# A change to a kernel

A Trainium2 kernel in raw Bass. Each change is traced through the code before it is run; then its result is given, and at the end why.

## The inputs

From the reference program:

~~~python
D_MODEL = 2048
BATCH = 1
SEQ = 512
DEPTH = 2
ROPE_THETA = 10000.0
ROPE_DIM = 64
Q_BLOCK = 128
NORM_EPS = 1e-6
NEG_INF = -1e30
DA_HEADS = 4
DA_QK_DIM = 64
DA_V_DIM = 128
DA_WIDTH = DA_HEADS * DA_V_DIM
DA_SUBLN_EPS = 1e-5
SW_HEADS = 16
SW_KV_HEADS = 2
SW_HEAD_DIM = 64
SW_WINDOW = 128
SW_WIDTH = SW_HEADS * SW_HEAD_DIM
SW_KV_WIDTH = SW_KV_HEADS * SW_HEAD_DIM
MLA_HEADS = 4
MLA_NOPE_DIM = 128
MLA_ROPE_DIM = 64
MLA_V_DIM = 128
MLA_Q_RANK = 512
MLA_KV_RANK = 512
MLA_WIDTH = MLA_HEADS * MLA_V_DIM
D_MIX = DA_WIDTH + SW_WIDTH + MLA_WIDTH
IN_SPLITS = (
    2 * DA_HEADS * DA_QK_DIM, 2 * DA_HEADS * DA_QK_DIM, DA_WIDTH, DA_WIDTH,
    SW_WIDTH, SW_KV_WIDTH, SW_KV_WIDTH, SW_WIDTH,
    MLA_Q_RANK, MLA_KV_RANK, MLA_ROPE_DIM, MLA_WIDTH,
)
D_IN = 5952
DEPTH_2 = 1
D_MIX_2 = D_MODEL
POOL_WIDTH = D_MIX_2 // 2
SSM_WIDTH = D_MIX_2 - POOL_WIDTH
POOL_WINDOWS = (2, 4, 8, 16)
N_POOL_GROUPS = len(POOL_WINDOWS)
POOL_GROUP = POOL_WIDTH // N_POOL_GROUPS
def setup_inputs(seed=0):
    out = dict(first_inputs(seed))
    for name, value in second_inputs(seed + 1).items():
        if name != "x":
            out[name + "_2"] = value
    return out
def setup_inputs(seed=0):
    import zlib
    import numpy as np
    out = dict(_drawn_inputs(seed))
    spreads = {}
    factors = {'diff_subln_w': 2.817,
     'sink_logits': 4.522,
     'mla_q_norm_w': 8.0,
     'mla_kv_norm_w': 8.0,
     'norm_gain_2': 8.0,
     'pool_scale_2': 23.295,
     'a_re_2': 64.0,
     'a_im_2': 62.968,
     'log_dt_2': 64.0,
     'b_re_2': 64.0,
     'b_im_2': 64.0,
     'c_re_2': 64.0,
     'c_im_2': 64.0,
     'final_gain_2': 7.711,
     'p_2': 8.0,
     'w_ple_2': 8.0,
     'w_ple_gate_2': 8.0}
    for name, (base, spread) in spreads.items():
        noise = np.random.default_rng([zlib.crc32(name.encode()), seed]).standard_normal(out[name].shape)
        drawn = base * np.exp(spread * noise) if base else spread * noise
        out[name] = __import__('jax').numpy.asarray(drawn.astype(out[name].dtype))
    for name, factor in factors.items():
        out[name] = (out[name] * factor).astype(out[name].dtype)
    return out
~~~

## The kernel

This version passes the check below. Parts that the changes do not touch are left out, as marked.

~~~python
from contextlib import ExitStack
import numpy as np
import concourse.bass as bass
from concourse import mybir
F32 = mybir.dt.float32
F32R = mybir.dt.float32r
BF16 = mybir.dt.bfloat16
I32 = mybir.dt.int32
ALU = mybir.AluOpType
ACT = mybir.ActivationFunctionType
AX = mybir.AxisListType.X
P = 128
T = 512
TT = T // P
D = 2048
KT = D // P
LAYERS = 2
RING = 4
# ... lines 19 to 28 left out
CHUNKS = T // 2
# ... lines 30 to 32 left out
CONST = {"ident": 0, "perm": 128, "mask": 256, "block": 512, "invf": 514, "icnt": 515, "end": 515 + 64}
# ... lines 34 to 36 left out
SSM_COLS = 3330
# ... lines 38 to 103 left out
class Chain:
    def __init__(self, eng, sem):
        self.eng, self.sem, self.n, self.i, self.per = eng, sem, 0, None, 0
    def link(self, ins):
        ins.then_inc(self.sem, 1)
        self.n += 1
        self.eng.wait_ge(self.sem, self.n if self.i is None else self.i * self.per + self.n)
    def mark(self, ins):
        ins.then_inc(self.sem, 1)
# ... lines 113 to 121 left out
def build_program(nc, x, positions, w_in, w_uq, w_ukv, w_out, p_2, w_in_2, w_pool_2, w_glu_2, w_out_2, w_ple_2,
                  w_ple_gate_2, params, ssm_params, consts, out):
    at, UNITS, ROUNDS = plan_units()
    with ExitStack() as ctx:
# ... lines 126 to 131 left out
        tiles = sb("tiles", [P, KT, T])
# ... lines 133 to 137 left out
        att = sb("att", [P, 9216])
# ... lines 139 to 141 left out
        cst = sb("cst", [P, CONST["end"]])
# ... lines 143 to 147 left out
        tiles_flat = tiles[:, :, :].rearrange("p k n -> p (k n)")
# ... lines 149 to 159 left out
        wide = att[:, 0:8192].rearrange("p (k n) -> p k n", k=KT)
# ... lines 161 to 176 left out
        ab_st = tiles_flat[:, 0:2048].rearrange("p (k r n) -> p k r n", k=8, r=2)
        ca_st = tiles_flat[:, 2048:4096].rearrange("p (k r n) -> p k r n", k=8, r=2)
        cb_st = cst[:, 256:512].rearrange("p (k n) -> p k n", k=8)
        gates_p = att[:, 4096:8192].rearrange("p (k n) -> p k n", k=8)
        tanh_s = [cos_t, sin_t]
# ... lines 182 to 191 stand in the diff
            return 2 + min(30, 30 * (m + 1) // STEPS)
        gemm_ps = ctx.enter_context(nc.psum_tensor("gemm_ps", [P, 2, T], F32))
# ... lines 194 to 196 left out
        x_dram = nc.dram_tensor("x_scratch", [P, KT, T], F32).ap()
        gate_dram = nc.dram_tensor("gate_scratch", [P, KT, T], F32).ap()
        raw_in = [sem(f"raw_in{i}") for i in range(RING)]
        whi_done = sem("whi_done")
        wlo_done = sem("wlo_done")
        mm_done = sem("mm_done")
        bank_taken = [sem("bank0_taken"), sem("bank1_taken")]
# ... lines 204 to 217 left out
        gates_in, x_back, x_out = sem("gates_in"), sem("x_back"), sem("x_out")
        xnew = sem("xnew")
# ... lines 220 to 226 left out
        ssm_in, ssm_tp, ssm_tpc = sem("ssm_in"), sem("ssm_tp"), sem("ssm_tpc")
# ... lines 228 to 237 left out
        for l in range(LAYERS):
            order += [f"cq{l}", f"ckv{l}", f"post{l}", f"x{l + 1}"]
        order += ["fin"]
        NORMS = {k: i for i, k in enumerate(order)}
# ... lines 242 to 246 left out
        def unit_end(key, units):
            return 2 * RING + 2 * (at[key][0] + units)
        ATT_ITEMS = 48
        FIRST = {"C": 0, "A": 16, "B": 32}
        SCALE = {"A": 64 ** -0.5, "B": 64 ** -0.5, "C": 192 ** -0.5}
# ... lines 252 to 259 stand in the diff
        for l in range(LAYERS):
            for key, t0 in (("cg", 12), ("ag", 0), ("bg0", 4), ("bg1", 8)):
                for r in range(2):
                    gate_rounds.append(at[(key, l)][1] + r)
# ... lines 264 to 267 left out
        def _(sp):
            def slot_free(u):
                sp.wait_ge(wlo_done, u + 1)
            def load(u, slot, dst, src, inc=32):
                sp.dma_start(dst, src).then_inc(raw_in[slot], inc)
            def wide_cols(key, w, col0, pairs):
                u0 = at[key][0]
                with sp.Fori(0, pairs) as i:
                    for j in range(4):
                        slot_free(u0 + i * 4 + j)
                        load(None, j, w_raw[:, j], w[:, j * UK:(j + 1) * UK, bass.ds(i * UC + col0, UC)])
            for l in range(LAYERS):
# ... lines 280 to 283 left out
                u0 = at[("ckr", l)][0]
                for j in range(4):
                    slot_free(u0 + j)
                    for half in range(2):
                        load(None, j, w_raw[:, j, :, half * 64:half * 64 + 64],
                             w[:, j * UK:(j + 1) * UK, C_KR:C_KR + 64], 16)
                u0 = at[("uq", l)][0]
# ... lines 291 to 302 left out
                u0 = at[("ukv", l)][0]
# ... lines 304 to 319 left out
            u0 = at[("wp", 0)][0]
            for g in range(4):
                slot_free(u0 + g)
                load(None, g, w_raw[:, g, 0:2], w_pool_2[0, g].rearrange("(k p) f -> p k f", p=P))
            wg = w_glu_2[0].rearrange("(k p) f -> p k f", p=P)
            u0 = at[("glu", 0)][0]
            with sp.Fori(0, 4) as i:
                for h in range(2):
                    for j in range(2):
                        slot_free(u0 + i * 4 + 2 * h + j)
                        for half in range(2):
                            load(None, 2 * h + j, w_raw[:, 2 * h + j, :, half * 128:half * 128 + 128],
                                 wg[:, j * UK:(j + 1) * UK, bass.ds(i * 256 + (h * 128 + 1024 - half * 1024), 128)], 16)
            wide_cols(("wo2", 0), w_out_2[0].rearrange("(k p) f -> p k f", p=P), 0, 8)
            wp = w_ple_2[0].rearrange("(k p) f -> p k f", p=P)
            u0 = at[("ple", 0)][0]
            with sp.Fori(0, 2) as i:
                for j in range(4):
                    slot_free(u0 + i * 4 + j)
                    load(None, j, w_raw[:, j, 0:2], wp[:, :, bass.ds(i * 1024 + j * 256, 256)])
            wide_cols(("pleg", 0), w_ple_gate_2[0].rearrange("(k p) f -> p k f", p=P), 0, 8)
            out_t = out[0].rearrange("(t p) d -> p t d", p=P)
            for c in range(4):
                sp.wait_ge(fin_ev, 4 * c + 4)
                sp.dma_start(out_t[:, :, c * 512:(c + 1) * 512], out_tok[:, :, c * 512:(c + 1) * 512]).then_inc(fin_out, 16)
            sp.wait_ge(fin_out, 64)
            sp.wait_ge(x_out, 16 * (LAYERS + 1))
            sp.wait_ge(gate_out, 16 * 8 * (LAYERS + 1))
        @block.gpsimd
        def _(pool):
            pool.nop().then_inc(wlo_done, RING)
            with pool.Fori(0, UNITS // RING) as i:
                for s in range(RING):
                    pool.wait_ge(whi_done, i * RING + (s + 1))
# ... lines 354 to 356 left out
        def _(act):
            own = Chain(act, act_own)
            split_to = [0]
            def split_one(u, slot, turn):
                act.wait_ge(raw_in[slot], turn * 32 + 32)
                act.wait_ge(mm_done, u * 2 + 2)
                act.copy(w_hi[:, slot], w_raw[:, slot]).then_inc(whi_done, 1)
            def split_until(u):
                a, b = split_to[0], min(u, UNITS)
                while a < b and (a % RING or b - a < 2 * RING):
                    split_one(a, a % RING, a // RING)
                    a += 1
                if b > a:
                    n = (b - a) // RING
                    with act.Fori(0, n) as i:
                        for s in range(RING):
                            split_one(i * RING + (a + s), s, i + a // RING)
                    a += n * RING
                    while a < b:
                        split_one(a, a % RING, a // RING)
                        a += 1
                split_to[0] = max(split_to[0], b)
            def through(key, units):
                split_until(at[key][0] + units + RING)
# ... lines 381 to 432 left out
            def attention(l, br, key, g0):
                u0 = at[key][0]
                for m in range(LAST):
                    if m in GATES_AT:
                        for f in range(2):
                            gate_step(g0 + GATES_AT[m], f)
# ... lines 439 to 441 left out
                        pt_step(l, br, m - 2)
                    if m < 16 and br == "B":
# ... lines 444 to 451 stand in the diff
            def param(dst, src):
                nonlocal n_par
# ... lines 454 to 461 left out
            for i, t in enumerate((sin_t, cos_t)):
# ... lines 463 to 465 left out
            split_until(RING)
            for kt in range(KT):
# ... lines 468 to 472 left out
                act.activation(act_hi[:, kt], tiles[:, kt], ACT.Copy, scale=C("pre", kt)).then_inc(hi_done, 1)
                if kt == 1:
                    act.wait_ge(lam_mm, 1)
                    act.activation(C("elam", 0, 4), s_ps[:, 0, 0:4], ACT.Exp).then_inc(lam_exp, 1)
            act.wait_ge(tok_ev, KT)
            act.dma_start(x_dram[:, :, :], tiles[:, :, :]).then_inc(x_out, 16)
            root("x0")
            for l in range(LAYERS):
                through(("cq", l), 8)
                root(f"cq{l}")
                for kt in range(4):
# ... lines 484 to 487 left out
                through(("ckv", l), 8)
# ... lines 489 to 494 left out
                for r in range(2):
                    through(("cg", l), 4 * r + 4)
# ... lines 497 to 499 left out
                through(("ukv", l), 4)
                attention(l, "C", ("ag", l), g + 2)
                through(("av", l), 8)
                attention(l, "A", ("bg0", l), g + 4)
                through(("bq", l), 4)
                act.wait_ge(sub_var, l + 1)
                act.activation(att[:, 2048:4096], att[:, 2048:4096], ACT.Sqrt).then_inc(sub_sqrt, 1)
                through(("bkv", l), 4)
                attention(l, "B", ("bg1", l), g + 6)
                split_until(at[("wo", l)][0] + RING)
# ... lines 510 to 514 left out
                act.dma_start(wide, gate_dram[:, :, :]).then_inc(gates_in, 16)
                for kt in range(KT):
                    act.wait_ge(y_ready, KT * l + kt + 1)
                    act.wait_ge(mm_done, unit_end(("bg1", l), 8))
                    act.activation(act_hi[:, kt], tiles[:, kt], ACT.Copy, scale=0.5).then_inc(hi_done, 1)
                act.wait_ge(y_ready, KT * (l + 1))
                act.wait_ge(x_out, 16 * (l + 1))
                act.dma_start(wide, x_dram[:, :, :]).then_inc(x_back, 16)
                through(("wo", l), 32)
                root(f"post{l}")
                for kt in range(KT):
                    act.wait_ge(xnew, KT * l + kt + 1)
                    act.wait_ge(mm_done, unit_end(("wo", l), 32))
                    act.activation(act_hi[:, kt], tiles[:, kt], ACT.Copy,
                                   scale=C("pre", 16 + kt) if l == 0 else C("gain2", kt)).then_inc(hi_done, 1)
                    act.wait_ge(sq_used, KT * (l + 1) + kt - 1)
                    act.activation(sq[:, kt % 2], tiles[:, kt], ACT.Square).then_inc(sq_done, 1)
# ... lines 532 to 540 stand in the diff
            through(("si", 0), 5)
            act.wait_ge(ssm_e0, 1)
            act.activation(rows[:, 0], rows[:, 0], ACT.Exp).then_inc(ssm_exp, 1)
            act.activation(rows[:, 2], rows[:, 1], ACT.Sin, scale=0.5)
            act.activation(rows[:, 3], rows[:, 3], ACT.Sin).then_inc(ssm_exp, 1)
            through(("si", 0), 16)
# ... lines 547 to 554 left out
            def gates_out(r):
                act.wait_ge(ssm_tp, 5)
                if r:
                    act.wait_ge(gate_out, 16 * (8 * LAYERS + r))
# ... lines 559 to 563 left out
                act.wait_ge(gates_in, 16 * LAYERS)
                act.dma_start(gate_dram[:, 2 * r:2 * r + 2, :], gate_raw[:, :, :]).then_inc(gate_out, 16)
            u0 = at[("sg", 0)][0]
            rounds_out = 0
            trig(0)
            for m in range(STEPS):
                while 4 * rounds_out + 4 <= units_by(m):
                    split_until(u0 + 4 * rounds_out + 4 + RING)
# ... lines 572 to 581 left out
            act.wait_ge(gate_out, 16 * 8 * (LAYERS + 1))
            act.wait_ge(gelu_in, 9)
            act.wait_ge(ssm_y, STEPS)
            act.dma_start(att[:, 0:8192].rearrange("p (k n) -> p k n", k=KT), gate_dram[:, :, :]).then_inc(gates_back, 16)
# ... lines 586 to 597 left out
            for r in range(4):
                through(("pi", 0), 4 * r + 4)
                for h in range(2):
                    for n in (4 * r + 2 * h, 4 * r + 2 * h + 1):
                        gate_tanh_step(n)
                    through(("pi", 0), min(16, 4 * r + 5 + h))
                if r < 2:
                    pool_split_hi(r)
            for h in range(2):
                through(("wp", 0), h + 1)
# ... lines 608 to 611 left out
            through(("wp", 0), 4)
            def split_y2(kt):
                if kt == 0:
                    act.wait_ge(y_ready, 2 * KT + 1)
                if kt == 8:
                    act.wait_ge(y_ready, 2 * KT + 2)
                    act.wait_ge(mm_done, unit_end(("glu", 0), 16))
# ... lines 619 to 629 stand in the diff
            act.dma_start(wide, x_dram[:, :, :]).then_inc(x_back, 16)
            act.dma_start(att[:, 8192:9216].rearrange("p (t d) -> p t d", t=4),
                          p_2[0, 0].rearrange("(t p) d -> p t d", p=P)).then_inc(p_in, 16)
            through(("wo2", 0), 4)
# ... lines 634 to 636 left out
            through(("wo2", 0), 32)
            act.wait_ge(mm_done, unit_end(("wo2", 0), 32))
            for kt in range(KT):
                act.wait_ge(bank_taken[kt % 2], at[("wo2", 0)][1] + kt // 2 + 2)
                act.copy(act_hi[:, kt], tiles[:, kt]).then_inc(hi_done, 1)
                if kt % 2:
                    through(("ple", 0), kt // 2 + 1)
            act.wait_ge(p_in, 16)
            act.wait_ge(pt_tp, 1)
# ... lines 646 to 654 stand in the diff
            for f in range(2):
                act.wait_ge(mm_done, unit_end(("pleg", 0), 31) + f + 1)
# ... lines 657 to 659 left out
            for kt in range(KT):
# ... lines 661 to 664 left out
        def _(dve):
            own = Chain(dve, dve_own)
            tt, ts, stt = dve.tensor_tensor, dve.tensor_scalar, dve.scalar_tensor_tensor
            def round_done(key, last_unit, f):
                dve.wait_ge(mm_done, last_unit * 2 + (2 * RING + 2 * at[key][0] + f + 1))
            def take(f, dst, scale=rstd, ps=gemm_ps):
                if scale is None:
# ... lines 672 to 674 left out
            def lo_part(version, kt, scale):
                dve.wait_ge(hi_done, VERS[version] + kt + 1)
                if scale is None:
                    ins = tt(act_lo[:, kt], tiles[:, kt], act_hi[:, kt].bitcast(F32), ALU.subtract)
                else:
                    ins = stt(act_lo[:, kt], tiles[:, kt], scale, act_hi[:, kt].bitcast(F32), ALU.mult, ALU.subtract)
                ins.then_inc(act_ready, 1)
            def square_sum(first):
                for kt in range(4):
# ... lines 684 to 686 left out
                    else:
                        own.link(tt(sq[:, 1], t, t, ALU.mult))
                        ins = tt(sq[:, 0], sq[:, 0], sq[:, 1], ALU.add)
                        if kt < 3:
                            own.link(ins)
                        else:
                            ins.then_inc(ssq_in, 1)
            def rms(norm, n_feat):
                to = rstd_lat if norm[0] == "c" else rstd[:]
                if norm[0] == "x":
                    dve.wait_ge(sq_used, KT * (int(norm[1:]) + 1))
                else:
                    dve.wait_ge(ssq_out, SSQ[norm])
                ts(to, o_ps[:, 0, :], 1.0 / n_feat, EPS, ALU.mult, ALU.add).then_inc(var_done, 1)
# ... lines 701 to 731 left out
            def max_step(l, br, m):
# ... lines 733 to 751 left out
                else:
# ... lines 753 to 755 left out
                    ts(sm[:, 4:4 + nc_], sm[:, 0:nc_], -SCALE[br], None, ALU.mult).then_inc(maxed, 1)
            def norm_step(l, br, m):
# ... lines 758 to 773 left out
                else:
                    own.link(dve.reciprocal(sm[:, 20:21], sm[:, 8:9]))
                    ts(p0, p0, sm[:, 20:21], None, ALU.mult).then_inc(normed, 1)
# ... lines 777 to 803 left out
            dve.tensor_copy(mask_b[:], cst[:, 384:512]).then_inc(ready, 1)
            dve.wait_ge(par_in, 16 * N_PAR)
            ang, turns = tiles[:, 14], tiles[:, 13]
            own.link(dve.tensor_copy(turns, tiles[:, 15].bitcast(I32)))
            own.link(ts(ang, turns, cst[:, 514:515], None, ALU.mult))
            for i, t in enumerate((sin_t, cos_t)):
                own.link(ts(turns, ang, 1 / TWO_PI, 0.25 * i, ALU.mult, ALU.add))
                own.link(ts(turns, turns, MAGIC, -MAGIC, ALU.add, ALU.add))
                own.link(stt(t[:], turns, -PI_1, ang, ALU.mult, ALU.add))
                own.link(stt(t[:], turns, -PI_2, t[:], ALU.mult, ALU.add))
                own.link(stt(t[:], turns, -PI_3, t[:], ALU.mult, ALU.add))
                own.link(ts(t[:], t[:], i * TWO_PI / 4, PI_SAFE, ALU.add, ALU.min))
                ts(t[:], t[:], -PI_SAFE, None, ALU.max).then_inc(trig_in, 1)
            tt(C("prod", 0, 2)[0:64], C("lam4", 0, 2)[0:64], C("lam4", 2, 2)[0:64], ALU.mult)
            tt(C("prod", 2, 2)[0:64], C("lam4", 4, 2)[0:64], C("lam4", 6, 2)[0:64], ALU.mult).then_inc(lam_sum, 1)
            for l in range(LAYERS):
                ts(C("sub", l), C("sub", l), 1.0 - LAM_INIT[l], None, ALU.mult)
            for kt in range(KT):
# ... lines 822 to 829 left out
            for l in range(LAYERS):
                own.link(ts(C("lam", l), C("lam", l), LAM_INIT[l], None, ALU.add))
            for l in range(LAYERS):
                if l:
                    rms(f"x{l}", D)
                dve.wait_ge(x_out, 16 * (l + 1))
                for r in range(2):
                    for f in range(2):
                        round_done(("cq", l), 4 * r + 3, f)
                        take(f, tiles[:, 12 + 2 * r + f], ps=s_ps if r else gemm_ps)
                dve.wait_ge(rcol_tp, l + 1)
# ... lines 841 to 851 left out
                for r, (u, dst) in enumerate(((0, 12), (1, 14), (None, 9))):
                    for f in range(2):
                        round_done(("uq", l), 2 + f if u is None else u, 1 if u is None else f)
# ... lines 855 to 882 left out
                for r in range(2):
                    for t in range(4):
                        round_done(("av", l), 4 * r + 3, t // 2)
                        ins = ts(tiles[:, 8 + t, r * 256:(r + 1) * 256],
                                 gemm_ps[:, t // 2, (t % 2) * 256:(t % 2) * 256 + 256], C("rcol", t), None, ALU.mult)
                        if t % 2:
                            ins.then_inc(bank_taken[t // 2], 1)
# ... lines 890 to 900 left out
                for i, ps in enumerate((s_ps, t_ps)):
                    ins = ts(att[:, 2048 + 1024 * i:3072 + 1024 * i], ps[:, :, :].rearrange("p a n -> p (a n)"),
                             1.0 / 128, SUB_EPS, ALU.mult, ALU.add)
                ins.then_inc(sub_var, 1)
# ... lines 905 to 915 left out
                for t in range(4):
                    ins = ts(v_b[:, t], gemm_ps[:, 1, t * 128:(t + 1) * 128], C("rcol", t), None, ALU.mult)
                ins.then_inc(bank_taken[1], 1)
                rope(l, "B", [tiles[:, 4 + k] for k in range(8)] + [k_b])
                dve.wait_ge(roped, l * ROPE_N + 20)
                for gg in range(2):
                    for half in range(2):
                        ins = dve.tensor_copy(k_dup[64 * half:64 * half + 64, gg], k_b[64 * gg:64 * gg + 64])
                ins.then_inc(kv_dup, 1)
# ... lines 925 to 927 left out
                for kt in range(KT + 1):
                    if kt < KT:
                        tt(tiles[:, kt], tiles[:, kt], wide[:, kt], ALU.mult).then_inc(y_ready, 1)
                    if kt:
                        dve.wait_ge(y_ready, KT * l + kt)
                        lo_part(f"y{l}", kt - 1, 0.5)
                own.link(dve.memset(sq[:, 0], 0.0))
                with dve.Fori(0, 8) as i:
                    own.enter(i, 4)
                    for f in range(2):
                        t = tiles_flat[:, bass.ds(i * 1024 + f * 512, T)]
# ... lines 939 to 947 left out
                pre = [C("pre", 16 + kt) if l == 0 else C("gain2", kt) for kt in range(KT)]
                for kt in range(KT + 1):
                    if kt < KT:
                        own.link(tt(tiles[:, kt], tiles[:, kt], rstd[:], ALU.mult))
                        stt(tiles[:, kt], tiles[:, kt], C("post", 16 * l + kt), wide[:, kt],
                            ALU.mult, ALU.add).then_inc(xnew, 1)
                    if kt:
# ... lines 955 to 965 stand in the diff
                    take(f, tiles[:, 8 + 2 * r + f], ps=s_ps if r == 1 else gemm_ps)
            take_inputs(0)
            dve.wait_ge(ssm_exp, 1)
# ... lines 969 to 977 stand in the diff
            own.link(stt(ang, tmp, -PI_2, ang, ALU.mult, ALU.add))
            own.link(stt(ang, tmp, -PI_3, ang, ALU.mult, ALU.add))
            own.link(ts(tmp, ang, 2 / TWO_PI, None, ALU.mult))
            own.link(ts(f_hi, tmp, 4096.0, MAGIC, ALU.mult, ALU.add))
            own.link(ts(f_hi, f_hi, -MAGIC, 1 / 4096, ALU.add, ALU.mult))
            own.link(tt(f_lo, tmp, f_hi, ALU.subtract))
            own.link(ts(sn, ang, PI_SAFE, -PI_SAFE, ALU.min, ALU.max))
            own.link(tt(den, are, are, ALU.mult))
            own.link(tt(tmp, aim, aim, ALU.mult))
            own.link(tt(den, den, tmp, ALU.add))
            dve.reciprocal(den, den).then_inc(ssm_e0, 1)
            dve.wait_ge(ssm_e0, 1)
            dve.wait_ge(ssm_exp, 3)
            mag = lre
            own.link(tt(tmp, half, half, ALU.mult))
# ... lines 993 to 1000 stand in the diff
            own.link(tt(q_re, q_re, den, ALU.mult))
# ... lines 1002 to 1014 stand in the diff
            own.link(tt(bb[:, 0], bb[:, 0], bt, ALU.subtract))
            own.link(tt(bb[:, 1], b_raw[:, 1], qc[0], ALU.mult))
            own.link(tt(bt, b_raw[:, 0], qc[1], ALU.mult))
# ... lines 1018 to 1024 stand in the diff
            own.link(tt(ab[:, 0], bb[:, 0], ac[0], ALU.mult))
            own.link(tt(bt, bb[:, 1], ac[1], ALU.mult))
            own.link(tt(ab[:, 0], ab[:, 0], bt, ALU.subtract))
            own.link(tt(ab[:, 1], bb[:, 1], ac[0], ALU.mult))
            own.link(tt(bt, bb[:, 0], ac[1], ALU.mult))
            own.link(tt(ab[:, 1], ab[:, 1], bt, ALU.add))
            dve.wait_ge(ssm_tpc, 2)
            for i, ps in enumerate((s_ps, t_ps)):
                ins = dve.tensor_copy(att[:, 1024 * i:1024 * i + 1024], ps[:, :, :].rearrange("p a n -> p (a n)"))
            ins.then_inc(ssm_tp, 1)
            take_inputs(2)
            dve.wait_ge(ssm_tpc, 3)
            for i, ps in enumerate((s_ps, t_ps)):
                for r in range(2):
                    for g in range(2):
                        src = ps[:, :, :].rearrange("p a (t r q g c) -> p (a t) r q g c", t=2, r=2, q=4, g=2)[:, :, r, :, g, :]
                        dst = c_st[:, 4 * i:4 * i + 4].rearrange("p t r (q g c) -> p t r q g c", q=4, g=2)[:, :, r, :, g, :]
# ... lines 1042 to 1048 stand in the diff
                  for r in range(2)]
            own.link(tt(ca4[0], c4[0], a4[0], ALU.mult))
            own.link(tt(ct, c4[1], a4[1], ALU.mult))
            own.link(tt(ca4[0], ca4[0], ct, ALU.add))
            take_inputs(3)
            own.link(tt(ca4[1], c4[1], a4[0], ALU.mult))
            own.link(tt(ct, c4[0], a4[1], ALU.mult))
            own.link(tt(ca4[1], ca4[1], ct, ALU.subtract))
            dve.wait_ge(ssm_tpc, 4)
# ... lines 1058 to 1064 stand in the diff
                ins = dve.tensor_copy(tiles_flat[:, 1024 * i:1024 * i + 1024], ps[:, :, :].rearrange("p a n -> p (a n)"))
            ins.then_inc(ssm_tp, 1)
            one = ones[:, 0:1].broadcast_to([P, CHUNKS])
            own.link(dve.tensor_tensor_scan(chunk_no, one, one, -1.0, ALU.mult, ALU.add))
            HALVES = [slice(h * CHUNKS, (h + 1) * CHUNKS) for h in range(2)]
            def angles(n):
                c, s = cs_sn[n % 2]
                last = [None, None]
                def op(h, ins):
                    last[h] = own.mark(ins)
                def after(h):
                    own.wait(last[h])
                for stage in range(7):
                    for h, v in enumerate(HALVES):
# ... lines 1079 to 1081 left out
                        if stage == 0:
                            op(h, ts(s[:, v], chunk_no, t_hi, MAGIC, ALU.mult, ALU.add))
                        elif stage == 1:
                            op(h, ts(s[:, v], s[:, v], -MAGIC, None, ALU.add))
# ... lines 1086 to 1089 left out
                        elif stage == 4:
                            op(h, ts(c[:, v], s[:, v], MAGIC, -MAGIC, ALU.add, ALU.add))
# ... lines 1092 to 1095 left out
            def state_step(n):
# ... lines 1097 to 1111 left out
                for z in (z_re, z_im):
                    if z is z_im:
                        dve.wait_ge(bu_read, n + 1)
                    for h, v in enumerate(HALVES):
                        mag = scol[:, 0, 2 * n + h:2 * n + h + 1].broadcast_to([P, CHUNKS])
# ... lines 1117 to 1175 left out
            for r in range(4):
# ... lines 1177 to 1183 left out
                for f in range(2):
                    dve.wait_ge(bank_taken[f], at[("pi", 0)][1] + r + 2)
                    pool_tile(r * 2 + f)
                    for n in (4 * r + 2 * f, 4 * r + 2 * f + 1):
                        dve.wait_ge(gate_tanh, 16 * LAYERS + n + 1)
# ... lines 1189 to 1211 left out
            for r in range(8):
# ... lines 1213 to 1217 left out
                ins = tt(tiles[:, 8 + r], tiles[:, 8 + r], gates_s[:, r], ALU.mult)
                if r == 7:
                    ins.then_inc(y_ready, 1)
# ... lines 1221 to 1223 left out
            dve.wait_ge(x_back, 16 * (LAYERS + 1))
            def add_residual(i):
                for f in range(2):
                    round_done(("wo2", 0), i * 4 + 3, f)
                    at_k = bass.ds(i * 1024 + f * 512, T)
                    tt(tiles_flat[:, at_k], gemm_ps[:, f, :], wide_flat[:, at_k], ALU.add).then_inc(bank_taken[f], 1)
# ... lines 1230 to 1246 left out
            with dve.Fori(0, 8) as i:
                own.enter(i, 6)
                for f in range(2):
                    at_k = bass.ds(i * 1024 + f * 512, T)
                    w, t = wide_flat[:, at_k], tiles_flat[:, at_k]
# ... lines 1252 to 1260 left out
            for kt in range(KT):
                stt(tiles[:, kt], tiles[:, kt], C("fgain", kt), rstd[:], ALU.mult, ALU.mult).then_inc(fin_scaled, 1)
        @block.tensor
        def _(pe):
# ... lines 1265 to 1268 left out
                pe.matmul(ps, left_hi, right_lo, start=False, stop=False, skip_group_check=True)
                return pe.matmul(ps, left_lo, right_hi, start=False, stop=last, skip_group_check=True)
# ... lines 1271 to 1276 stand in the diff
                        for k in range(nk):
                            st, en = first and k == 0, last and k == nk - 1
# ... lines 1279 to 1287 left out
                    if len(banks) == 1:
                        mm.then_inc(mm_done, 2)
                    elif jobs:
# ... lines 1291 to 1293 left out
            PAIR = [[cols(0)], [cols(128)]]
            V_PAIR = [[("t", 2 * b + t, 0, 256, 256 * t) for t in range(2)] for b in range(2)]
            def one_pair(key, p, j, op=wide_op, banks=PAIR, turn=0, ps=gemm_ps):
                u0, r0 = at[key]
                unit(p * 4 + (u0 + j), j, [p + r0, p + r0] if ps is gemm_ps else None, banks, op,
                     (j + turn) % 4 * UK, UK, j == 0, j == 3, ps)
            def ready_tiles(version, n):
                pe.wait_ge(act_ready, VERS[version] + n)
            def pairs(key, n, first=0, version=None, banks=PAIR, turn=0):
                with pe.Fori(first, n) as i:
                    for j in range(4):
                        if version:
                            ready_tiles(version, 4 * j + 4)
                        one_pair(key, i, j, banks=banks, turn=turn)
# ... lines 1308 to 1310 left out
            def x_square(v, kt):
                pe.wait_ge(sq_done, KT * v + kt + 1)
                pe.matmul(o_ps[:, 0, :], ones[:], sq[:, kt % 2], start=kt == 0, stop=kt == KT - 1).then_inc(sq_used, 1)
            def rope(l, br, views):
                for k, (t, sems) in enumerate(views):
# ... lines 1316 to 1390 left out
                mm.then_inc(pv_done, 1)
            def attention(l, br, key):
# ... lines 1393 to 1404 stand in the diff
            x_tok = att[:, 0:8192].rearrange("p (t d) -> p t d", t=TT)
            for kt in range(KT):
# ... lines 1407 to 1419 left out
                if kt % 4 == 1 and kt > 4:
                    ready_tiles("x0", kt - 1)
                    one_pair(("cq", 0), 0, kt // 4 - 1)
            x_square(0, KT - 1)
            ready_tiles("x0", KT)
            one_pair(("cq", 0), 0, 3)
            for l in range(LAYERS):
                if l == 0:
                    pe.wait_ge(lam_exp, 1)
                for j in range(4) if l else ():
# ... lines 1430 to 1432 left out
                    one_pair(("cq", l), 0, j)
# ... lines 1434 to 1440 left out
                u0, r0 = at[("ckr", l)]
# ... lines 1442 to 1445 left out
                u0, r0 = at[("uq", l)]
# ... lines 1447 to 1450 left out
                pe.wait_ge(wlo_done, u0 + 3 + RING + 1)
# ... lines 1452 to 1469 left out
                u0, r0 = at[("ukv", l)]
# ... lines 1471 to 1487 left out
                for j in range(4):
                    one_pair(("bq", l), 0, j)
# ... lines 1490 to 1496 left out
                for j in range(4):
                    one_pair(("bkv", l), 0, j, banks=[[cols(0)], [("t", t, 128, 128, 128 * t) for t in range(4)]])
# ... lines 1499 to 1508 left out
            for j in range(4):
                for kt in range(4 * j, 4 * j + 4):
                    x_square(LAYERS, kt)
                ready_tiles(f"x{LAYERS}", 4 * j + 4)
                one_pair(("si", 0), 0, j)
# ... lines 1514 to 1526 stand in the diff
                        ps = (s_ps if k < 4 else t_ps)[:, k % 4 // 2, (k % 2) * 256 + r * 128:(k % 2) * 256 + r * 128 + 128]
                        mm = pe.transpose(ps, c_raw[:, r, k].rearrange("p d n -> p (d n)") if v == 1 else bd[:, r, k], ident)
                mm.then_inc(ssm_tpc, 1)
            for v in range(2):
                pe.wait_ge(ssm_tp, 2 + v)
                state_rows(v)
                for j in range(4):
                    one_pair(("si", 0), 2 + v, j)
            pe.wait_ge(ssm_tp, 4)
            for n in range(32):
                k, q = n // 4, n % 4
                for r in range(2):
                    mm = pe.matmul(o_ps[32 * q:32 * q + 32, 0, 32 * k:32 * k + 32], bd[:, r, k, 32 * q:32 * q + 32],
                                   c_st[:, k, r, 32 * q:32 * q + 32], start=r == 0, stop=r == 1)
            mm.then_inc(ssm_tpc, 1)
            for j in range(2):
                one_pair(("sg", 0), 0, j)
# ... lines 1544 to 1595 left out
            u0, r0 = at[("wp", 0)]
# ... lines 1597 to 1599 left out
            u0, r0 = at[("glu", 0)]
# ... lines 1601 to 1617 left out
            u0, r0 = at[("ple", 0)]
# ... lines 1619 to 1651 left out
~~~

## The check

Each version is built for the chip and then run in the instruction-level simulator with its race detector on. The run must end, and the outputs must be finite and agree with the reference within bounds. A version can fail by a data race, a semaphore race, a deadlock, NaN or inf, wrong values, a read of memory that it has not written, or a refusal by the build. The simulator fills memory that was never written with NaN and refuses most reads of bytes that still belong to an earlier tile.

## Change 1, to the kernel above

~~~diff
--- before.py
+++ after.py
@@ -182,10 +182,13 @@
         gates_s = att[:, 0:4096].rearrange("p (k n) -> p k n", k=8)
         wide_flat = att[:, 0:8192]
         scol = sb("scol", [P, 7, 32])
-        b_raw = tiles_flat[:, 0:1024].rearrange("p (r k c) -> p r k c", r=2, k=32)
-        c_raw = tiles_flat[:, 1024:3072].rearrange("p (r k d n) -> p r k d n", r=2, k=8, d=2)
-        a_rows = tiles_flat[0:32, 3072:3328].rearrange("p (r n) -> p r n", r=2)
-        dt_rows = tiles_flat[0:32, 3328:3330]
+        SSM_AT = 4096
+        b_raw = att[:, SSM_AT:SSM_AT + 1024].rearrange("p (r k c) -> p r k c", r=2, k=32)
+        c_raw = att[:, SSM_AT + 1024:SSM_AT + 3072].rearrange("p (r k d n) -> p r k d n", r=2, k=8, d=2)
+        a_rows = att[0:32, SSM_AT + 3072:SSM_AT + 3328].rearrange("p (r n) -> p r n", r=2)
+        dt_rows = att[0:32, SSM_AT + 3328:SSM_AT + 3330]
+        rows = att[0:32, 7680:9216].rearrange("p (k n) -> p k n", k=12)
+        bd = tiles_flat[:, 0:2048].rearrange("p (r k n) -> p r k n", r=2, k=8)
         out_tok = wide_flat.rearrange("p (t d) -> p t d", t=TT)
         STEPS = 16
         def units_by(m):
@@ -252,8 +255,8 @@
         def item(l, br, m):
             return l * ATT_ITEMS + FIRST[br] + m, m // 4, m % 4
         LAST = 16 + 4
-        UNIT_AT = {0: 0, 2: 1, 5: 2, 7: 3, 10: 4, 12: 5, 15: 6, 17: 7}
-        GATES_AT = {8: 0, 18: 1}
+        HALF_AT = {h + h // 6: h for h in range(16)}
+        GATES_AT = {9: 0, 18: 1}
         ROPES = {"C": 0, "A": 3, "B": 11}
         ROPE_N = 20
         gate_rounds, gate_tile = [], []
@@ -444,8 +447,8 @@
                         exp_step(l, br, m)
                     if m - 1 in GATES_AT:
                         gate_store(g0 + GATES_AT[m - 1])
-                    if m in UNIT_AT:
-                        split_until(u0 + UNIT_AT[m] + 1 + RING)
+                    if m in HALF_AT and HALF_AT[m] % 2:
+                        split_until(u0 + HALF_AT[m] // 2 + 1 + RING)
             act.dma_start(cst[:, :], consts).then_inc(cst_in, 16)
             pos_i = tiles[:, 15, :].bitcast(I32)
             n_par = 0
@@ -532,9 +535,7 @@
                 act.wait_ge(xnew, KT * (l + 1))
                 act.dma_start(x_dram[:, :, :], tiles[:, :, :]).then_inc(x_out, 16)
                 root(f"x{l + 1}")
-            act.wait_ge(x_out, 16 * (LAYERS + 1))
-            act.dma_start(tiles_flat[:, 0:SSM_COLS], ssm_params).then_inc(ssm_in, 16)
-            rows = att[0:32, 8192:9216].rearrange("p (k n) -> p k n", k=8)
+            act.dma_start(att[:, SSM_AT:SSM_AT + SSM_COLS], ssm_params).then_inc(ssm_in, 16)
             through(("si", 0), 4)
             act.wait_ge(ssm_in, 16)
             act.activation(dt_rows, dt_rows, ACT.Exp).then_inc(ssm_exp, 1)
@@ -619,11 +620,12 @@
                 act.activation(act_hi[:, (kt + 8) % 16], tiles[:, kt], ACT.Copy,
                                scale=0.5 if kt < 8 else 0.25).then_inc(hi_done, 1)
             for r in range(8):
-                through(("glu", 0), 2 * r + 2)
+                through(("glu", 0), 2 * r + 1)
                 act.wait_ge(mm_done, unit_end(("glu", 0), 2 * r + 1) + 1)
                 if r:
                     act.wait_ge(bank_taken[1], at[("glu", 0)][1] + r + 1)
                 act.activation(tanh2, gemm_ps[:, 0, :], ACT.Tanh, scale=0.5).then_inc(bank_taken[0], 1)
+                through(("glu", 0), 2 * r + 2)
                 split_y2(r)
             for kt in range(8, KT):
                 split_y2(kt)
@@ -646,9 +648,11 @@
             split_until(at[("pleg", 0)][0] + RING)
             with act.Fori(0, 7) as i:
                 u0, r0 = at[("pleg", 0)]
-                for s in range(RING):
+                for s in range(RING - 1):
                     split_one(i * RING + (u0 + RING + s), s, i + (u0 + RING) // RING)
                 for f in range(2):
+                    if f:
+                        split_one(i * RING + (u0 + 2 * RING - 1), RING - 1, i + (u0 + RING) // RING)
                     act.wait_ge(mm_done, i * 8 + (unit_end(("pleg", 0), 3) + f + 1))
                     act.wait_ge(pleg_tanh, i * 2 + (f + 1))
                     act.activation(sq[:, f], gemm_ps[:, f, :], ACT.Tanh, scale=0.5).then_inc(bank_taken[f], 1)
@@ -955,11 +959,7 @@
                         dve.wait_ge(xnew, KT * l + kt)
                         lo_part(f"x{l + 1}", kt - 1, pre[kt - 1])
             rms(f"x{LAYERS}", D)
-            dve.wait_ge(x_out, 16 * (LAYERS + 1))
-            rows = att[0:32, 8192:9216].rearrange("p (k n) -> p k n", k=8)
-            rows2 = att[0:32, 4096:5120].rearrange("p (k n) -> p k n", k=8)
-            lre, ang, half, sn, tmp, f_hi, f_lo = rows[:, 0], rows[:, 1], rows[:, 2], rows[:, 3], rows[:, 4], rows[:, 5], rows[:, 6]
-            n_re, n_im, den, q_re, q_im, dec, f_re, mag2 = (rows2[:, k] for k in range(8))
+            lre, ang, half, sn, tmp, f_hi, f_lo, n_re, n_im, den, q_re, q_im = (rows[:, k] for k in range(12))
             def take_inputs(r):
                 for f in range(2):
                     round_done(("si", 0), 4 * r + 3, f)
@@ -969,9 +969,8 @@
             are, aim = a_rows[:, 0], a_rows[:, 1]
             own.link(ts(are, are, -1e-4, None, ALU.min))
             for g in range(2):
-                own.link(ts(dec[:, 64 * g:64 * g + 64], are[:, 64 * g:64 * g + 64], dt_rows[:, g:g + 1], None, ALU.mult))
+                own.link(ts(lre[:, 64 * g:64 * g + 64], are[:, 64 * g:64 * g + 64], dt_rows[:, g:g + 1], None, ALU.mult))
                 own.link(ts(ang[:, 64 * g:64 * g + 64], aim[:, 64 * g:64 * g + 64], dt_rows[:, g:g + 1], None, ALU.mult))
-            own.link(dve.tensor_copy(lre, dec))
             own.link(ts(tmp, ang, 1 / TWO_PI, None, ALU.mult))
             own.link(ts(tmp, tmp, MAGIC, -MAGIC, ALU.add, ALU.add))
             own.link(stt(ang, tmp, -PI_1, ang, ALU.mult, ALU.add))
@@ -993,8 +992,7 @@
             own.link(stt(tmp, tmp, -2.0, mag, ALU.mult, ALU.mult))
             own.link(stt(n_re, mag, -1.0, tmp, ALU.add, ALU.add))
             own.link(tt(n_im, mag, sn, ALU.mult))
-            own.link(ts(f_re, n_re, 1.0, None, ALU.add))
-            own.link(tt(mag2, mag, mag, ALU.mult))
+            own.link(tt(half, mag, mag, ALU.mult))
             own.link(tt(q_re, n_re, are, ALU.mult))
             own.link(tt(tmp, n_im, aim, ALU.mult))
             own.link(tt(q_re, q_re, tmp, ALU.add))
@@ -1002,13 +1000,15 @@
             own.link(tt(q_im, n_im, are, ALU.mult))
             own.link(tt(tmp, n_re, aim, ALU.mult))
             own.link(tt(q_im, q_im, tmp, ALU.subtract))
+            own.link(ts(n_re, n_re, 1.0, None, ALU.add))
             tt(q_im, q_im, den, ALU.mult).then_inc(ssm_tp, 1)
             take_inputs(1)
             dve.wait_ge(ssm_tpc, 1)
             own.link(dve.tensor_copy(scol[:, :, :], t_ps[:, 0, 0:224].rearrange("p (k n) -> p k n", k=7)))
-            bb = att[:, 5120:6144].rearrange("p (r k c) -> p r k c", r=2, k=32)
-            bt = att[:, 4096:4608].rearrange("p (k c) -> p k c", k=32)
-            bd = att[:, 6144:8192].rearrange("p (r k g c) -> p r k g c", r=2, k=32, g=2)
+            bb = tiles_flat[:, 2048:3072].rearrange("p (r k c) -> p r k c", r=2, k=32)
+            bt = tiles_flat[:, 3072:3584].rearrange("p (k c) -> p k c", k=32)
+            bd_g = tiles_flat[:, 0:2048].rearrange("p (r k g c) -> p r k g c", r=2, k=32, g=2)
+            dve.wait_ge(x_out, 16 * (LAYERS + 1))
             qc = [scol[:, 3 + r, :].unsqueeze(2).broadcast_to([P, 32, 16]) for r in range(2)]
             own.link(tt(bb[:, 0], b_raw[:, 0], qc[0], ALU.mult))
             own.link(tt(bt, b_raw[:, 1], qc[1], ALU.mult))
@@ -1018,7 +1018,7 @@
             own.link(tt(bb[:, 1], bb[:, 1], bt, ALU.add))
             for r in range(2):
                 for g in range(2):
-                    ins = ts(bd[:, r, :, g, :], bb[:, r], cst[:, 512 + g:513 + g], None, ALU.mult)
+                    ins = ts(bd_g[:, r, :, g, :], bb[:, r], cst[:, 512 + g:513 + g], None, ALU.mult)
             ins.then_inc(ssm_tp, 1)
             ab = att[:, 8192:9216].rearrange("p (r k c) -> p r k c", r=2, k=32)
             ac = [scol[:, 5 + r, :].unsqueeze(2).broadcast_to([P, 32, 16]) for r in range(2)]
@@ -1042,7 +1042,7 @@
                         ins = ts(dst, src, cst[:, 512 + g:513 + g], 1.0 - 2.0 * r, ALU.mult, ALU.mult)
             ins.then_inc(ssm_tp, 1)
             dve.wait_ge(ssm_tp, 4)
-            ct = att[:, 5120:6144].rearrange("p (k q c) -> p k q c", k=8, q=4)
+            ct = att[:, 4096:5120].rearrange("p (k q c) -> p k q c", k=8, q=4)
             c4 = [c_st[:, :, r].rearrange("p k (q c) -> p k q c", q=4) for r in range(2)]
             ca4 = [ca_st[:, :, r].rearrange("p k (q c) -> p k q c", q=4) for r in range(2)]
             a4 = [scol[:, 5 + r, :].rearrange("p (k q) -> p k q", q=4).unsqueeze(3).broadcast_to([P, 8, 4, 32])
@@ -1058,7 +1058,7 @@
             dve.tensor_copy(cst[:, 256:512], o_ps[:, 0, 0:256])
             for r in range(2):
                 for g in range(2):
-                    ins = ts(bd[:, r, :, g, :], ab[:, r], cst[:, 512 + g:513 + g], None, ALU.mult)
+                    ins = ts(bd_g[:, r, :, g, :], ab[:, r], cst[:, 512 + g:513 + g], None, ALU.mult)
             ins.then_inc(ssm_tp, 1)
             dve.wait_ge(ssm_tpc, 5)
             for i, ps in enumerate((s_ps, t_ps)):
@@ -1271,6 +1271,8 @@
             def unit(u, slot, rnd, banks, op, k0, nk, first, last, ps=gemm_ps):
                 pe.wait_ge(wlo_done, u + (RING + 1))
                 for f, jobs in enumerate(banks):
+                    if jobs is None:
+                        continue
                     if first and jobs and rnd is not None:
                         pe.wait_ge(bank_taken[f], rnd[f] + 1)
                     for n, job in enumerate(jobs):
@@ -1393,12 +1395,13 @@
                 for m in range(LAST):
                     if m < 16:
                         score_step(l, br, m)
+                    if m in HALF_AT:
+                        p, j, f = HALF_AT[m] // 8, HALF_AT[m] // 2 % 4, HALF_AT[m] % 2
+                        one_pair(key, p, j, banks=[PAIR[0], None] if f == 0 else [None, PAIR[1]])
                     if 2 <= m < 18:
                         tp_step(l, br, m - 2)
                     if 3 <= m < 19:
                         pv_step(l, br, m - 3)
-                    if m in UNIT_AT:
-                        one_pair(key, UNIT_AT[m] // 4, UNIT_AT[m] % 4)
             pe.nop().then_inc(mm_done, 2 * RING)
             pe.wait_ge(cst_in, 16)
             pe.wait_ge(ready, 1)
@@ -1514,13 +1517,9 @@
             for j in range(4):
                 one_pair(("si", 0), 1, j, ps=s_ps)
             pe.wait_ge(ssm_tp, 1)
-            rows = att[0:32, 8192:9216].rearrange("p (k n) -> p k n", k=8)
-            rows2 = att[0:32, 4096:5120].rearrange("p (k n) -> p k n", k=8)
-            for k, r in enumerate((rows2[:, 7], rows[:, 5], rows[:, 6], rows2[:, 3], rows2[:, 4], rows2[:, 6],
-                                   rows2[:, 1])):
+            for k, r in enumerate(rows[:, v] for v in (2, 5, 6, 10, 11, 7, 8)):
                 mm = pe.transpose(t_ps[:, 0, 32 * k:32 * k + 32], r, ident[0:32, 0:32])
             mm.then_inc(ssm_tpc, 1)
-            bd = att[:, 6144:8192].rearrange("p (r k n) -> p r k n", r=2, k=8)
             def state_rows(v):
                 for k in range(8):
                     for r in range(2):
~~~

### Trace

1. Hunks in order.
- H1: `b_raw`, `c_raw`, `a_rows`, `dt_rows` move from `tiles_flat[0:3330]` to `att[4096:7426]`. `rows` becomes `att[0:32, 7680:9216]` (12 rows of 128). The PE view `bd` moves to `tiles_flat[0:2048]`.
- H2: `UNIT_AT` becomes `HALF_AT`; `GATES_AT` key 8 becomes 9.
- H3: ACT splits on odd halves only (`whi_done`, `mm_done`).
- H4: ACT drops `wait_ge(x_out, 48)`; the `ssm_params` DMA now writes `att[:, 4096:7426]`.
- H5: glu loop, `through` split around the Tanh.
- H6: pleg loop, the slot 3 split moves between f=0 and f=1.
- H7: DVE drops `wait_ge(x_out, 48)`; 12 names in `rows`.
- H8: `lre` is written directly; the copy from `dec` goes.
- H9, H10: mag² goes into `half`; `n_re += 1` in place; `bb`, `bt`, `bd_g` move to `tiles_flat`; the `x_out` wait is added back before them.
- H11 to H13: `bd_g` writes; `ct` moves to `att[4096:5120]`.
- H14, H15: `unit` skips `None` banks; attention issues half units.
- H16: the transposes read `rows` 2, 5, 6, 10, 11, 7, 8.

2. H4: is `att[4096:7426]` free when the DMA issues? It lies in `wide` (k = 8 to 14), filled by the `x_back` DMA and read by `stt(tiles[:, kt], ..., wide[:, kt], ...).then_inc(xnew, 1)`. For l=1 ACT runs `act.wait_ge(xnew, KT * (l + 1))` = 32 just before. All 16 reads carry an increment, so 32 means all are complete. Each read followed the fill. The source of the in-flight `x_dram` store is `tiles`, not `att`, so the removed `x_out` wait is not needed here.

3. H7: DVE loses `wait_ge(x_out, 48)`. The ACT DMA `dma_start(x_dram, tiles[:, :, :]).then_inc(x_out, 16)` reads all 16 tiles. The next DVE writes to `tiles` come from `take(f, tiles[:, 8 + 2 * r + f], ...)`:
- `take_inputs(0)` writes tiles 8 and 9.
- `take_inputs(1)` writes tiles 10 and 11.
- The new `dve.wait_ge(x_out, 16 * (LAYERS + 1))` stands after both, following the `scol` copy.

Does anything else order these writes after the DMA's read?

4. Waits ahead of `take_inputs(0)`:
- `rms("x2")` waits `sq_used >= 48`, raised by PE `x_square`, which follows ACT squares issued before the DMA.
- `round_done(("si",0), 3, f)` waits `mm_done` of si unit 3, which follows `wlo_done`, `whi_done` and an ACT copy.
- The weights of si units 0 to 3 were split by `through(("wo", l), 32)`, which reaches `+ RING` units past wo if si follows directly; that is before the DMA issue.
- A later ACT copy would in any case follow only the DMA's issue. The Trainium skill, "DMA: Bandwidth & Descriptors", states that the completion semaphore is the ordering an author has for a DMA.

5. Was `x_out` reachable through another path? In the old code ACT also waited `x_out >= 48`, and H4 removes that wait. `ssm_exp >= 1` comes after `take_inputs(0)` anyway. The `ssm_in` DMA is issued on the same queue after the store. SP waits on `x_out` only at the end. PE shows no `x_out` wait in the printed lines. In the layer loop the passing code guards the same pattern with `dve.wait_ge(x_out, 16 * (l + 1))` before `take(f, tiles[:, 12 + ...])`; l=1 gives only 32. Lines 701 to 731 (rest of `rms`) and 672 to 674 (body of `take`) are left out. On the printed lines, the DVE write of tile 8 and the DMA read of tile 8 are unordered: a write-after-read race.

6. H1 and H7 layout. `rows` starts at 7680, above the parameter end 7426, and 7680 + 1536 = 9216 fits `att`. Rows 0 to 3 (7680 to 8192) lie in `wide[:, 15]`, last read by the DVE `stt` of kt=15, which `wait_ge(xnew, 32)` in the trailing trip covers. The ACT indices `rows[:, 0..3]` still mean lre, ang, half, sn.

7. H8 to H10 values.
- `half` is last read in `tt(tmp, half, half)`, linked, before mag² overwrites it; the ACT write of `half` is covered by `ssm_exp >= 3`.
- `n_re + 1` comes after its last uses in `q_re` and `q_im`, and is linked before the `ssm_tp` increment.
- H16 order: old (mag2, f_hi, f_lo, q_re, q_im, f_re, n_im). New rows 2, 5, 6, 10, 11, 7, 8 are half = mag², f_hi, f_lo, q_re, q_im, n_re + 1, n_im. These match.

8. `bb`, `bt`, `bd_g` cover `tiles_flat[0:3584]`, tiles 0 to 6, written after the new `x_out` wait. The ACT reads of these tiles precede the DMA issue through `xnew` and `hi_done`, and the squares precede `sq_used`. `ab` = `att[8192:9216]` overlaps rows 4 to 11 and is written after `ssm_tpc >= 1`, so the transposes are done. `ca_st` overlaps `bb` and `bt` and is written after their linked last reads.

9. `ct` = `att[4096:5120]` is `b_raw`, last read by linked DVE ops; `c_raw` starts at 5120. `bd` aliases `ab_st`: the second `bd_g` write follows `ssm_tpc >= 4` (the matmuls reading `bd`), and the final copy into `tiles_flat[0:2048]` follows `ssm_tpc >= 5`. The placement of `c_st` is left out; the printed copy into `att[0:2048]` is clear of the parameters.

10. H2, H3, H14, H15. `h + h // 6` gives m = 0 to 5 for h 0 to 5, m = 7 to 12 for h 6 to 11, and m = 14 to 17 for h 12 to 15.
- `banks` has length 2, so each half raises `mm_done` by 1 and each unit still totals 2, as long as lines 1291 to 1293 (left out) increment by 1.
- Round 0 ends at h=7, m=8, so the gate at 9 follows it. Round 1 ends at m=17, with its gate at 18.
- PE at h=8 (m=9) waits `bank_taken[0]` from DVE's `gate_take` at m=9, after `score_step(9)` and before `tp_step(7)`. DVE's `gate_take` comes first in its trip and needs PE only up to m=8, so no cycle forms.

11. H5 and H6. At r=0, `through(glu, 1)` splits to u0+5; the Tanh waits for the first increment of unit 1; `through(glu, 2)` then waits for unit 1 whole. The unit totals are unchanged. In pleg at i=0 the slot 3 split of unit u0+7 waits `mm_done >= 2(u0+7)+2`, which is the end of unit u0+3 and needs no bank release from this round. The order is legal through i=6.

12. Weighing. The attention reorderings come earlier in the run and the glu and pleg ones later; they close on the printed counts, with some risk in omitted lines. The aliasing moves close. The remaining fault is step 5: `take_inputs(0)` writes `tiles[:, 8]` while the third `x_dram` store may still read it, and the DVE wait that ordered them now stands after the write. The race detector is expected to report a data race there.

Verdict before the run: it fails with a data race (chance of passing: 10 in 100).

### Result

The version failed with a data race.

~~~text
RaceCondition: Single-core race (core 0)
WRITE(tiles) without proper synchronization with prior op READ(tiles) that updates x_out to 48, but this WRITE only waited on x_out >= 32. The prior op is SDMA packets on HWDGE queue of Activation (qActDynamicHW) engines 0,1,2,3,4,5,6,7,8,9,10,11,12,13,14,15 (#29 on engine 0).
Prior Instruction I-3414 : ACT DMACopy wait:S[xnew]>=32 out=[dt.float32@x_scratch_set:[[8192, 128], [1, 8192]]] in=[dt.float32@tiles_set:[[8192, 128], [1, 8192]]] queue=qActDynamicHW mode=Copy oob_is_err=True cce_op=AluOpType.bypass single_packet=False ant_dge_precooked=True  update:S[x_out]+=16
Current Instruction I-6922 : DVE TensorTensor wait:S[mm_done]>=559 out=[dt.float32@tiles_set+4096:[[8192, 128], [1, 512]]] in=[dt.float32@gemm_ps_set:[[1024, 128], [1, 512]], dt.float32@rstd_set:[[512, 128], [1, 512]]] op=AluOpType.mult  update:S[bank0_taken]++1
~~~

## Trying a fix

Step 5 found it. I-6922 is the bank 0 multiply of `take_inputs(0)`, writing tile 8 (`tiles_set+4096`) with only `x_out >= 32`; I-3414 is the third store, raising `x_out` to 48. The DVE wait for 48 must precede `take_inputs(0)`, covering tiles 8 to 11 too.

~~~diff
--- before.py
+++ after.py
@@ -965,4 +965,5 @@
                     round_done(("si", 0), 4 * r + 3, f)
                     take(f, tiles[:, 8 + 2 * r + f], ps=s_ps if r == 1 else gemm_ps)
+            dve.wait_ge(x_out, 16 * (LAYERS + 1))
             take_inputs(0)
             dve.wait_ge(ssm_exp, 1)
@@ -1009,5 +1010,4 @@
             bt = tiles_flat[:, 3072:3584].rearrange("p (k c) -> p k c", k=32)
             bd_g = tiles_flat[:, 0:2048].rearrange("p (r k g c) -> p r k g c", r=2, k=32, g=2)
-            dve.wait_ge(x_out, 16 * (LAYERS + 1))
             qc = [scol[:, 3 + r, :].unsqueeze(2).broadcast_to([P, 32, 16]) for r in range(2)]
             own.link(tt(bb[:, 0], b_raw[:, 0], qc[0], ALU.mult))
~~~

The moved wait orders every later DVE write of `tiles`, those of `bb`, `bt` and `bd_g` included, after the full count of the third store. It cannot deadlock: ACT issues that store after `xnew >= 32`, which DVE has already raised. ACT's own wait stays removed, but its later reload of `x_dram` is ordered after the store through DVE. The remaining risk is a second fault in the moved views or the glu and pleg splits, whose left-out lines may matter. Chance of passing: 85 in 100.

The patched version passed the check.

The run confirms that one DVE wait for 48 before `take_inputs(0)` ends the reported race. It tested none of change 1's hunks alone, and the patched version was not run on a chip. The patch cures the fault and gives up the overlap of `take_inputs(0)` with the third store. Another place is inside `take_inputs`, between `round_done` and `take`. The order of the reload through DVE shows in the printed `act.wait_ge(y_ready, 2 * KT + 2)` ahead of it; whether a left-out ACT line also waits on `x_out` is not shown.

## Why change 1 failed

The rule that decides the case is from the Trainium skill, "DMA: Bandwidth & Descriptors": what tells an engine that a DMA is done with its bytes is the completion semaphore at its full increment, so a compute write over the source of a DMA on the ACT queue needs a wait from which that DMA's completion follows. Before the change, the DVE wait ahead of `take_inputs(0)` protected these writes; change 1 moved it behind them.

A chip is exposed too (not run): if the `take` wins, projection output lands in `x_dram`, which is read back into `wide` for `add_residual`.

The trace in hindsight. Step 5 decided it. Step 8 holds a false clause: "The ACT reads of these tiles precede the DMA issue through `xnew` and `hi_done`". `xnew` is raised by DVE and gates those reads; their completion reaches DVE through `hi_done` (`lo_part`) and `sq_used >= 48` (`rms`). The finding there stands. Step 4 assumed si follows wo; steps 5, 9 and 10 rested on left-out lines. The message settles that `rms` and `take` hide no wait for `x_out >= 48`. The patched version leaves the half units, the glu and pleg reorderings and the new aliases as they are, so its pass closes those doubts for the simulator only.

To carry over. When a wait on a DMA's semaphore is moved later, list every write to the DMA's source and every access to its destination between the old and new position of the wait. Each of them by a compute engine still needs a wait from which the DMA's completion follows, whether this one or one on another path.
